# A change to a kernel

A Trainium2 kernel in raw Bass. Each change is traced through the code before it is run; then its result is given, and at the end why.

## The inputs

From the reference program:

~~~python
D_MODEL = 1024
BATCH = 1
SEQ = 256
DEPTH = 2
HEAD_DIM = 64
GROUP_HEADS = 4
GROUP_WIDTH = GROUP_HEADS * HEAD_DIM
N_GROUPS = 4
MIX_WIDTH = N_GROUPS * GROUP_WIDTH
ROPE_THETA = 10000.0
EPS = 1e-6
Q_BLOCK = 128
NEG = -1e30
MLA_Q_RANK = 192
MLA_KV_RANK = 128
MLA_NOPE = 64
MLA_ROPE = 32
MLA_V = 64
MLA_QK = MLA_NOPE + MLA_ROPE
SWA_KV_HEADS = 2
WINDOW = 128
MOBA_BLOCK = 256
MOBA_TOPK = 3
D_FF = 2816
CONV_WIDTH = 3
PLE_DIM = 256
SB_COLS = 3 * GROUP_WIDTH
MLA_COLS = MLA_Q_RANK + MLA_KV_RANK + MLA_ROPE
SWA_COLS = GROUP_WIDTH + 2 * SWA_KV_HEADS * HEAD_DIM
MOBA_COLS = 3 * GROUP_WIDTH
OFF_SB = 0
OFF_MLA = OFF_SB + SB_COLS
OFF_SWA = OFF_MLA + MLA_COLS
OFF_MOBA = OFF_SWA + SWA_COLS
N_IN = OFF_MOBA + MOBA_COLS
kernel_name = 'hybrid_parallel_head_groups_block'
_drawn_inputs = setup_inputs
def setup_inputs(seed: int = 0) -> dict:
    key = jax.random.key(seed)
    ks = jax.random.split(key, 32)
    f32 = jnp.float32
    def nrm(k, shape, fan_in):
        return jax.random.normal(k, shape, f32) * (fan_in ** -0.5)
    def gain(k, shape):
        return 1.0 + 0.05 * jax.random.normal(k, shape, f32)
    L = DEPTH
    return {
        'x': jax.random.normal(ks[0], (BATCH, SEQ, D_MODEL), f32),
        'p': jax.random.normal(ks[1], (DEPTH, BATCH, SEQ, PLE_DIM), f32),
        'positions': jnp.tile(jnp.arange(SEQ, dtype=jnp.int32)[None, :], (BATCH, 1)),
        'attn_norm': gain(ks[2], (L, D_MODEL)),
        'w_in': nrm(ks[3], (L, D_MODEL, N_IN), D_MODEL),
        'mla_q_norm': gain(ks[4], (L, MLA_Q_RANK)),
        'mla_w_uq': nrm(ks[5], (L, MLA_Q_RANK, GROUP_HEADS * MLA_QK), MLA_Q_RANK),
        'mla_kv_norm': gain(ks[6], (L, MLA_KV_RANK)),
        'mla_w_ukv': nrm(ks[7], (L, MLA_KV_RANK, GROUP_HEADS * (MLA_NOPE + MLA_V)), MLA_KV_RANK),
        'mla_q_gain': gain(ks[8], (L, MLA_QK)),
        'mla_k_gain': gain(ks[9], (L, MLA_QK)),
        'swa_q_gain': gain(ks[10], (L, HEAD_DIM)),
        'swa_k_gain': gain(ks[11], (L, HEAD_DIM)),
        'swa_sinks': 0.5 * jax.random.normal(ks[12], (L, GROUP_HEADS), f32),
        'moba_q_gain': gain(ks[13], (L, HEAD_DIM)),
        'moba_k_gain': gain(ks[14], (L, HEAD_DIM)),
        'group_norm': gain(ks[15], (L, MIX_WIDTH)),
        'w_o': nrm(ks[16], (L, MIX_WIDTH, D_MODEL), MIX_WIDTH * 2 * DEPTH),
        'ffn_norm': gain(ks[17], (L, D_MODEL)),
        'w_up': nrm(ks[18], (L, D_MODEL, 2 * D_FF), D_MODEL),
        'conv_w': nrm(ks[19], (L, CONV_WIDTH, 2 * D_FF), CONV_WIDTH),
        'conv_b': 0.01 * jax.random.normal(ks[20], (L, 2 * D_FF), f32),
        'w_down': nrm(ks[21], (L, D_FF, D_MODEL), D_FF * 2 * DEPTH),
        'ple_proj': nrm(ks[22], (L, PLE_DIM, D_MODEL), PLE_DIM * 2 * DEPTH),
        'ple_gate': nrm(ks[23], (L, D_MODEL, D_MODEL), D_MODEL),
    }
def setup_inputs(seed=0):
    import zlib
    import numpy as np
    out = dict(_drawn_inputs(seed))
    spreads = {}
    factors = {'mla_q_norm': 4.667,
     'mla_q_gain': 4.278,
     'mla_k_gain': 4.526,
     'swa_q_gain': 4.066,
     'swa_k_gain': 4.485,
     'swa_sinks': 64.0,
     'moba_q_gain': 4.8,
     'moba_k_gain': 4.567,
     'conv_b': 8.0}
    for name, (base, spread) in spreads.items():
        noise = np.random.default_rng([zlib.crc32(name.encode()), seed]).standard_normal(out[name].shape)
        drawn = base * np.exp(spread * noise) if base else spread * noise
        out[name] = __import__('jax').numpy.asarray(drawn.astype(out[name].dtype))
    for name, factor in factors.items():
        out[name] = (out[name] * factor).astype(out[name].dtype)
    return out
~~~

## The kernel

This version passes the check below. Parts that the changes do not touch are left out, as marked.

~~~python
from contextlib import ExitStack
import numpy as np
import concourse.bass as bass
from concourse import mybir
F32 = mybir.dt.float32
F32R = mybir.dt.float32r
BF16 = mybir.dt.bfloat16
I32 = mybir.dt.int32
ALU = mybir.AluOpType
ACT = mybir.ActivationFunctionType
AX = mybir.AxisListType
P = 128
D = 1024
SEQ = 256
DEPTH = 2
TT = SEQ // P
KT = D // P
H = 4
HD = 64
# ... lines 20 to 23 left out
QR, KVR = 192, 128
NOPE, PE_DIM = 64, 32
QK = NOPE + PE_DIM
# ... lines 27 to 30 left out
OFF_SWA = OFF_MLA + QR + KVR + PE_DIM
OFF_MOBA = OFF_SWA + GW + 2 * 2 * HD
MLA_COLS = QR + KVR + PE_DIM
# ... lines 34 to 36 left out
S_MLAQ, S_MLAK = 256, 256 + QK
S_QN = S_MLAK + QK
S_KVN = S_QN + QR
S_SINK = S_KVN + KVR
S_ALL = S_SINK + H
RING = 3
DEEP = 6
# ... lines 44 to 49 left out
WO_ROWS = [(0, 2), (2, 2), (6, 1), (7, 1), (4, 2)]
GATE_ROWS = [(0, 2), (2, 2), (4, 2), (6, 1), (7, 1)]
U_WO = len(WIN_PARTS)
U_PROJ = U_WO + len(WO_ROWS)
U_FFN = U_PROJ + 1
# ... lines 55 to 60 left out
WHOLE = (M_MLA_A, M_MLA_B, U_PROJ)
# ... lines 62 to 66 left out
U_GATE = U_AFTER + 2
UNITS = U_GATE + len(GATE_ROWS)
assert UNITS % DEEP == 0 and LOOPS * 2 + LOOP_FROM == STEPS
MAGIC = 1.5 * 2.0 ** 23
TWO_PI = [6.28125, 0.0019353071693331003, 1.0253691153482577e-11]
SLOT = 2048
COLS = ([n * w for _, w, _, n in WIN_PARTS] + [n * D for _, n in WO_ROWS]
        + [SLOT] * (U_GATE - U_PROJ) + [n * D for _, n in GATE_ROWS])
assert len(COLS) == UNITS and max(COLS) == SLOT
# ... lines 76 to 92 left out
ST_ALL = _at[0]
GROUP_ORDER = [SB, MLA, MOBA, SWA]
PER_LAYER = {
# ... lines 96 to 102 stand in the diff
    "group_out": 4, "group_sq": 8, "group_done": 4, "sb_z": 3, "sb_abs": 3, "sb_exp": 3,
    "sb_log": 3, "sb_soft": 3, "sp_high": 3, "sp_low": 3, "sb_minus": 3, "sb_probs": 3, "groups_T": 4, "mix_ready": 4, "mix_low": 4,
    "wo_done": 3, "x_mid": 4, "tap2": 4 * STEPS, "tap1": 4 * STEPS, "conv_done": 4 * STEPS,
    "silu": STEPS, "prod": STEPS, "g_high": STEPS, "g_low": STEPS,
    "proj_done": 3, "pp_ready": 4, "down_done": 3, "x_mlp": 4, "gate_ready": 3, "sigmoid": 4, "ple_term": 4,
    "x_done": 4, "tables": 1, "sg_landed": 16, "uq_landed": 16, "uq2_landed": 16,
    "ukv_landed": 16, "conv_landed": 16, "p_landed": 16, "ng_landed": 16,
# ... lines 110 to 112 left out
EVEN_ODD = ((slice(0, HD), slice(0, H, 2)), (slice(HD, P), slice(1, H, 2)))
LOW_HIGH = ((slice(0, HD), slice(0, 2)), (slice(HD, P), slice(2, H)))
PART_BANKS = (5, 4, 6)
PART_COLS = (slice(512, 1024), slice(0, 512), slice(1024, 1536))
PARTS = 3
AT_START, AT_MIDDLE, AT_GATE = (4, 5, 6, 7), (4, 6, 5, 7), (4, 5, 6, 7)
PROJ_BANKS = (4, 6, 5, 7)
def part_heads(order, part):
    if part == 1:
        return slice(0, H)
    heads = order[part:part + 2]
    return slice(H + heads[0], H + heads[1] + 1, heads[1] - heads[0])
def build(nc, x_in, p_cols, positions, w_in, w_uq, w_ukv, attn_cols, norm_gains,
          small_gains, w_o, w_up, conv_cols, w_down, ple_proj, ple_gate, out):
    with ExitStack() as ctx:
        def sb(name, shape, dt=F32):
            return ctx.enter_context(nc.sbuf_tensor(name, shape, dt))
        def sem(name):
            return ctx.enter_context(nc.semaphore(name))
        with nc.sbuf_tensor("raw", [P, DEEP, SLOT], F32) as raw:
            pass
        wl = sb("wl", [P, DEEP, SLOT], F32R)
# ... lines 135 to 152 stand in the diff
        causal = sb("causal", [P, P], BF16)
        above = sb("above", [P, P], BF16)
        neg_tri = sb("neg_tri", [P, P])
# ... lines 156 to 158 left out
        inv_freq = sb("inv_freq", [P, HD // 2])
        pos_i = sb("pos_i", [P, TT], I32)
        pos_f = sb("pos_f", [P, TT])
        rope_c = sb("rope_c", [P, TT, HD])
        rope_s = sb("rope_s", [P, TT, HD])
        rope_c32 = sb("rope_c32", [P, TT, PE_DIM])
        rope_s32 = sb("rope_s32", [P, TT, PE_DIM])
        gc = sb("gc", [P, 4, TT, HD])
# ... lines 167 to 173 stand in the diff
        qk_moba = sb("qk_moba", [P, H + 2, SEQ])
        qk_swa = sb("qk_swa", [P, H + 1, SEQ])
        qk_sb = sb("qk_sb", [P, H + 2, SEQ])
# ... lines 177 to 182 stand in the diff
        pt = sb("pt", [P, 1536])
        st = sb("st", [P, ST_ALL])
        neg_half = sb("neg_half", [P, 16])
        ps = ctx.enter_context(nc.psum_tensor("ps", [P, 8, 512], F32))
# ... lines 187 to 196 stand in the diff
            return (gT_h if high else gT_l)[:, 0] if g == GROUP_ORDER[0] else (
                hT_h if high else hT_l)[:, 2 * g:2 * g + 2, :]
        cv = [pb[:, 0:1024].rearrange("p (a n) -> p a n", a=4),
              pt[:, 0:1024].rearrange("p (a n) -> p a n", a=4)]
        tmp2 = tmp[:].rearrange("p (t n) -> p t n", t=TT)
        raw_landed = [sem(f"raw_landed{n}") for n in range(DEEP)]
# ... lines 203 to 210 left out
        consts_made = sem("consts_made")
# ... lines 212 to 215 left out
        F = {name: sem(name) for name in PER_LAYER}
        block = ctx.enter_context(nc.Block())
        def load_small(eng, layer):
            eng.dma_start(sg[:], small_gains[layer].partition_broadcast(P)
                          ).then_inc(F["sg_landed"], 16)
            eng.dma_start(uq[:, 0, :], w_uq[layer][0:P, :]).then_inc(F["uq_landed"], 16)
            eng.dma_start(uq[0:QR - P, 1, :], w_uq[layer][P:QR, :]
                          ).then_inc(F["uq2_landed"], 16)
            eng.dma_start(ukv[:], w_ukv[layer]).then_inc(F["ukv_landed"], 16)
        def before(layer):
            return {name: layer * count for name, count in PER_LAYER.items()}
        def quarter(i):
            t, half = divmod(i, 2)
            return t, slice(half * 512, (half + 1) * 512)
# ... lines 230 to 233 left out
        def unit_done(eng, layer, u, turn=0):
            eng.wait_ge(w_used, turn * 6 + (layer * UNITS + u + 1 + RING))
        def highs(layer, u):
            return layer * (UNITS - len(WHOLE)) + u + 1 - len(WHOLE) if u >= U_FFN else (
                layer * (UNITS - len(WHOLE)) + LOWS[u + 1])
        def lows(layer, u):
            return layer * LOWS[U_POOL] + LOWS[u + 1]
        def ffn_lows(layer, u):
            return layer * (UNITS - U_POOL) + (u + 1 - U_POOL)
        @block.sync
        def _(sp):
            for t in range(TT):
                sp.dma_start(x[:, t, :], x_in[0, t * P:(t + 1) * P, :]).then_inc(x_landed[t], 16)
            for layer in range(DEPTH):
                base = before(layer)
                def load(src, u, turn=0):
                    slot, k = u % DEEP, src.shape[1]
                    if layer or u >= DEEP:
                        sp.wait_ge(w_used, turn * 6 + (layer * UNITS + u - DEEP + 1 + RING))
                    sp.dma_start(raw[:, slot, 0:COLS[u]].rearrange("p (k n) -> p k n", k=k),
                                 src).then_inc(raw_landed[slot], 16)
# ... lines 255 to 292 left out
        def _(pool):
            for t, v in ((neg_half, -0.5), (ident, 0.0), (causal, 0.0), (above, 0.0),
                         (neg_tri, -1.0), (neg_ones, -1.0)):
                pool.memset(t[:], v).then_inc(consts_made, 1)
            for j in range(HD // 2):
                freq = float(np.float32(ROPE_THETA ** (-2.0 * j / HD)))
                last = pool.memset(inv_freq[:, j:j + 1], freq)
            last.then_inc(consts_made, 1)
            pool.wait_ge(consts_made, 7)
            for t, op, fill, sign in ((ident, ALU.not_equal, 1.0, 1), (causal, ALU.is_ge, NEG, 1),
                                      (above, ALU.is_gt, NEG, -1), (neg_tri, ALU.is_ge, 0.0, 1)):
                pool.affine_select(out=t[:], in_=t[:], compare_op=op, fill=fill, base=0,
                                   pattern=[[-sign, P]], channel_multiplier=sign
                                   ).then_inc(consts_made, 1)
            pool.wait_ge(consts_made, 8)
            pool.tensor_copy(ident_b[:], ident[:]).then_inc(consts_made, 1)
            pool.wait_ge(consts_made, 12)
# ... lines 310 to 319 left out
            for layer in range(DEPTH):
                base = before(layer)
                def low(u, turn=0):
                    slot, n = u % DEEP, COLS[u]
                    pool.wait_ge(h_made, turn * 6 + highs(layer, u))
                    pool.tensor_tensor(wl[:, slot, 0:n], raw[:, slot, 0:n],
                                       wh[:, u % RING, 0:n].bitcast(F32), ALU.subtract
# ... lines 327 to 342 left out
                def heads_root(a, kh, rs, n):
                    m = TT * (H + kh)
                    pool.wait_ge(F["sums_ready"], base["sums_ready"] + n)
                    chained(mean(a, m, HD))
                    chained(inverse_root(a, m))
                    r = stat(a + m, m).rearrange("p (t h) -> p t h", t=TT)
                    query_scale(rs, r[:, :, 0:H], HD)
                for t in range(TT):
                    x_root(0, t)
                if layer == 0:
                    pool.wait_ge(F["roots"], 2)
                    pool.memset(uq[QR - P:P, 1, :], 0.0).then_inc(consts_made, 1)
                    pool.wait_ge(consts_made, 13)
                    for z in (qk_sb, qk_moba, qk_swa):
                        pool.memset(z[:, 0:H, :], 0.0).then_inc(consts_made, 1)
                    pool.wait_ge(consts_made, 16)
                def make_tables():
                    for i, c in enumerate((S_SWAQ, S_SWAK, S_MOBAQ, S_MOBAK)):
                        def gain(a, n):
                            return sg[:, a:a + n].unsqueeze(1).broadcast_to([P, TT, n])
                        for o, table, g in (
                                (gc[:, i], rope_c[:], gain(c, HD)),
# ... lines 365 to 367 left out
                    last.then_inc(F["tables"], 1)
                pool.wait_ge(F["sums_ready"], base["sums_ready"] + 1)
                mean(ST_L, 2, QR)
# ... lines 371 to 380 left out
                chained(mean(ST_M, 16, QK))
                chained(inverse_root(ST_M, 16))
                query_scale(RS_MLA, stat(ST_M + 16, 8).rearrange("p (t h) -> p t h", t=TT), QK)
# ... lines 384 to 395 left out
                for u in range(U_AFTER, UNITS):
# ... lines 397 to 401 left out
        def _(act):
# ... lines 403 to 412 left out
            for layer in range(DEPTH):
                base = before(layer)
                def high(u, turn=0, halves=False):
                    slot, n, c = u % DEEP, COLS[u], 0
                    act.wait_ge(raw_landed[slot],
                                (turn * (6 // DEEP) + (layer * (UNITS // DEEP) + u // DEEP + 1)) * 16)
# ... lines 419 to 421 left out
                    act.wait_ge(w_used, turn * 6 + (layer * UNITS + last + 1 + RING))
                    if halves:
                        c = n // 2
                        act.activation(wh[:, u % RING, 0:c], raw[:, slot, 0:c], ACT.Copy
                                       ).then_inc(F["sbq_high"], 1)
# ... lines 427 to 440 left out
                def copied(dst, src, ready, n, done, **kw):
                    if ready == "unit":
                        unit_done(act, layer, n)
                    else:
                        act.wait_ge(F[ready], base[ready] + n)
                    act.activation(dst, src, ACT.Copy, **kw).then_inc(F[done], 1)
# ... lines 447 to 477 left out
                def junk(t):
                    return lat[:, 768 + t * GW:768 + (t + 1) * GW]
                def group_mix(n):
                    g = GROUP_ORDER[n]
                    copied(mixed(True, g),
# ... lines 483 to 493 left out
                if layer == 0:
                    act.wait_ge(consts_made, 12)
                    for o, t in ((neg_tri_r, neg_tri), (neg_ones_r, neg_ones)):
                        act.activation(o[:], t[:], ACT.Copy).then_inc(signs_made, 1)
                high(M_SB_Q, halves=True)
                act.dma_start(pT[:], p_cols[layer]).then_inc(F["p_landed"], 16)
# ... lines 500 to 504 left out
                for t in range(TT):
                    act.wait_ge(F["pr_ready"], base["pr_ready"] + t + 1)
# ... lines 507 to 515 stand in the diff
                act.dma_start(ng[:], norm_gains[layer, D:3 * D].partition_broadcast(P)
                              ).then_inc(F["ng_landed"], 16)
                for t in range(TT):
                    copied(mq[:, t].rearrange("p h n -> p (h n)"), ps[:, 4 + 2 * t, 0:H * QK],
                           "mla_up", 1 + t, "mla_up_ready")
                    copied(pr[:, 0, t, :], ps[:, 5 + 2 * t, :], "lat_T", 2, "mla_up_ready")
                act.wait_ge(F["mla_up_ready"], base["mla_up_ready"] + 4)
                act.wait_ge(F["sums_ready"], base["sums_ready"] + 1)
                act.activation(rot[:, :, 0:H * QK], mq.rearrange("p t h n -> p t (h n)"),
# ... lines 525 to 533 left out
                for b in range(3):
                    c = slice(b * 512, (b + 1) * 512)
                    act.wait_ge(F["sb_z"], base["sb_z"] + b + 1)
                    act.activation(sb_e[:, c], ps[:, 4 + b, :], ACT.Abs).then_inc(F["sb_abs"], 1)
                for b in range(3):
                    c = slice(b * 512, (b + 1) * 512)
# ... lines 540 to 542 left out
                for b in range(3):
                    c = slice(b * 512, (b + 1) * 512)
# ... lines 545 to 552 left out
                def mT_out(t):
                    for a in range(2):
                        copied(mT[0:QK, a, :, t * P:(t + 1) * P],
                               ps[0:QK, a, :].rearrange("p (k n) -> p k n", k=H),
                               "mla_T", 1 + t, "mT_ready")
                for b in range(3):
                    act.wait_ge(F["sb_soft"], base["sb_soft"] + b + 1)
                    act.activation(sp_h[b], sb_sp[:, b * 512:(b + 1) * 512], ACT.Copy
# ... lines 561 to 566 left out
                for b in range(3):
                    c = slice(b * 512, (b + 1) * 512)
# ... lines 569 to 571 left out
                act.wait_ge(F["moba_qk"], base["moba_qk"] + 1)
# ... lines 573 to 586 left out
                for t in range(TT):
                    for rows, heads in EVEN_ODD:
                        copied(qk_moba[rows, heads, t * P:(t + 1) * P],
                               ps[rows, t, 0:256].rearrange("p (k n) -> p k n", k=2),
                               "moba_T", 1 + t, "mobaT_ready")
                    copied(qk_moba[:, H:H + 2, t * P:(t + 1) * P],
# ... lines 593 to 598 left out
                for t in range(TT):
                    for rows, heads in LOW_HIGH:
                        copied(qk_swa[rows, heads, t * P:(t + 1) * P],
                               ps[rows, 2 + t, 0:256].rearrange("p (k n) -> p k n", k=2),
                               "swa_T", 1 + t, "swaT_ready")
                    copied(qk_swa[:, H, t * P:(t + 1) * P], ps[:, 2 + t, 256:384],
                           "swa_T", 1 + t, "swaT_ready")
                group_squares(1)
# ... lines 607 to 612 stand in the diff
                act.activation(stat(SNK, 8), stat(SNK, 8), ACT.Exp).then_inc(F["sink_exp"], 1)
                group_mix(2)
                high(14)
# ... lines 616 to 618 left out
                def pp_out(n):
                    copied(pp[n], ps[:, PROJ_BANKS[n], :], *(
                        ("proj_done", n + 1) if n < 3 else ("unit", U_PROJ)), "pp_ready")
# ... lines 622 to 630 left out
                def mlp(s, par, this, u, turn=0):
# ... lines 632 to 653 left out
                    act.activation(gT_h[:, par], cv[par][:, 0:2, :], ACT.Copy
# ... lines 655 to 668 left out
                for b in range(4):
# ... lines 670 to 672 left out
                    else:
                        unit_done(act, layer, UNITS - 1)
# ... lines 675 to 680 left out
        def _(pe):
            pe.sem_inc(w_used, RING)
            pe.wait_ge(consts_made, 12)
            for layer in range(DEPTH):
                base = before(layer)
                def unit(u, turn=0):
                    if u in WHOLE:
                        pe.wait_ge(raw_landed[u % DEEP],
# ... lines 689 to 694 left out
                def split_product(dst, a_h, a_l, b_h, b_l, start, stop):
                    pe.matmul(dst, a_h, b_h, start=start, stop=False, skip_group_check=True)
                    pe.matmul(dst, a_h, b_l, start=False, stop=False, skip_group_check=True)
                    return pe.matmul(dst, a_l, b_h, start=False, stop=stop,
                                     skip_group_check=True)
                def project_tile(u, t, banks, col, quarters=None, part=None):
# ... lines 701 to 703 left out
                    for i in part or range(n):
                        k, c, tok = k0 + i, slice(i * w, (i + 1) * w), slice(t * P, (t + 1) * P)
# ... lines 706 to 718 left out
                def project_T(u, bank, columns=range(2), blocks=range(KT), halves=False):
                    slot, high = (u % DEEP, u % RING) if halves else unit(u)
# ... lines 721 to 744 left out
                def wide(u, n, k0, act_h, act_l, first, last, name=None, turn=0):
                    slot, high = unit(u, turn)
                    for b in range(4):
                        t, half = divmod(b, 2)
                        tok = slice(t * P, (t + 1) * P)
# ... lines 750 to 758 left out
                def scores(g, q, k, prev_mask, order=PAIRED):
# ... lines 760 to 767 left out
                    def tile_1(heads, bank):
                        for i, h in enumerate(heads):
                            o = ps[:, bank, i * 256:(i + 1) * 256]
                            pe.matmul(o, q(h)[:, P:SEQ], k(h)[:, 0:SEQ], start=(i == 0),
# ... lines 772 to 790 left out
                def pv(g, v, bank, order=PAIRED):
                    for part in range(PARTS):
                        pe.wait_ge(F["pt_ready"], base["pt_ready"] + PARTS * g + part + 1)
                        if part == 1:
                            for h in range(H):
                                pe.matmul(ps[:, bank, h * HD:(h + 1) * HD],
# ... lines 797 to 799 left out
                        for i, h in enumerate(order[part:part + 2]):
                            for k in range(TT):
                                c = PART_COLS[part].start + i * 256 + k * P
                                mm = pe.matmul(ps[:, bank, 256 + h * HD:256 + (h + 1) * HD],
# ... lines 804 to 821 left out
                pe.wait_ge(F["sbq_low"], base["sbq_low"] + 1)
# ... lines 823 to 828 left out
                for t in range(TT):
                    pe.wait_ge(F["lat_done"], base["lat_done"] + t + 1)
                    for n, (c, w) in enumerate(((0, P), (P, QR - P), (QR, KVR))):
                        mm = pe.transpose(ps[0:w, 4 + t, n * P:(n + 1) * P], pr[:, 0, t, c:c + w],
                                          ident[:])
                    mm.then_inc(F["lat_T"], 1)
# ... lines 835 to 852 stand in the diff
                project(M_MOBA_Q, (2, 3), 0)
                pe.wait_ge(F["mla_up_ready"], base["mla_up_ready"] + 4)
                for b in range(2):
# ... lines 856 to 863 left out
                for i, h in enumerate(PAIRED):
                    o = ps[:, 6, h * P:(h + 1) * P]
                    pe.matmul(o, qk_sb[:, H + h // 2, P:SEQ], qk_sb[:, h, P:SEQ],
# ... lines 867 to 871 left out
                def mla_T(t):
                    for a, src in ((0, mq), (1, mk)):
                        for h in range(H):
                            mm = pe.transpose(ps[0:QK, a, h * P:(h + 1) * P], src[:, t, h, :],
                                              ident[:])
                    mm.then_inc(F["mla_T"], 1)
                pe.wait_ge(F["v_ready"], base["v_ready"] + 2)
                pe.wait_ge(F["mla_qk"], base["mla_qk"] + 2)
                mla_T(0)
                project_tile(M_SWA_Q, 0, (7, 7), 0)
                project_tile(M_SWA_Q, 1, (7, 7), 256)
                pe.wait_ge(F["mT_ready"], base["mT_ready"] + 2)
                mla_T(1)
                pe.wait_ge(signs_made, 2)
                pe.wait_ge(F["sp_low"], base["sp_low"] + 3)
                for b in range(2):
                    for j in range(2):
# ... lines 889 to 893 left out
                        pe.matmul(o, neg_tri_r[:], pt_r[:, i * 256:(i + 1) * 256],
# ... lines 895 to 897 left out
                        mm = pe.matmul(o[:, P:256], neg_ones_r[:],
                                       pt_r[:, 1024 + h * P:1024 + (h + 1) * P], start=False,
# ... lines 900 to 903 left out
                pe.matmul(ps[:, 6, :], neg_tri_r[:], pt_r[:, 1024:1536], start=False, stop=True,
# ... lines 905 to 909 left out
                for t in range(TT):
                    for h in range(H):
                        o = ps[:, 7, t * 256 + h * HD:t * 256 + (h + 1) * HD]
                        c = PAIRED.index(h) * 256 + t * P
                        mm = pe.matmul(o, sb_e[:, c:c + P], v_sb[:, 0, h * HD:(h + 1) * HD],
                                       start=True, stop=(t == 0), skip_group_check=True)
                        if t == 1:
                            mm = pe.matmul(o, sb_e[:, 1024 + h * P:1024 + (h + 1) * P],
                                           v_sb[:, 1, h * HD:(h + 1) * HD], start=False,
# ... lines 919 to 929 left out
                def project_out(n, banks=range(4)):
# ... lines 931 to 933 left out
                    slot, high = unit(U_WO + n)
                    for b in banks:
# ... lines 936 to 938 left out
                        tok = slice(t * P, (t + 1) * P)
                        if last and b == 0:
                            for k, c in enumerate(cols):
                                pe.matmul(ps[:, b, :], act_h[:, k0 % 2 + k, tok], wh[:, high, c],
                                          start=False, stop=False, skip_group_check=True)
                                pe.matmul(ps[:, b, :], act_h[:, k0 % 2 + k, tok], wl[:, slot, c],
                                          start=False, stop=False, skip_group_check=True)
                            pe.wait_ge(F["mix_low"], base["mix_low"] + 4)
                            for k, c in enumerate(cols):
                                mm = pe.matmul(ps[:, b, :], act_l[:, k0 % 2 + k, tok], wh[:, high, c],
                                               start=False, stop=k == m - 1,
                                               skip_group_check=True)
                        else:
                            for k, c in enumerate(cols):
                                mm = split_product(ps[:, b, :], act_h[:, k0 % 2 + k, tok],
                                                   act_l[:, k0 % 2 + k, tok], wh[:, high, c],
                                                   wl[:, slot, c], n == 0 and k == 0,
# ... lines 956 to 960 left out
                pe.wait_ge(F["mT_ready"], base["mT_ready"] + 4)
                scores(0, lambda h: mT[0:QK, 0, h, :], lambda h: mT[0:QK, 1, h, :], None)
                pe.wait_ge(F["moba_qk"], base["moba_qk"] + 1)
# ... lines 964 to 993 left out
                pv(1, lambda h, k: v_moba[:, k, h * HD:(h + 1) * HD], 7)
# ... lines 995 to 1000 left out
                pv(2, lambda h, k: v_swa[:, k, (h // 2) * HD:(h // 2 + 1) * HD], 7,
# ... lines 1002 to 1004 left out
                def project_p(n):
                    slot, _ = unit(U_PROJ)
# ... lines 1007 to 1019 stand in the diff
                pe.wait_ge(F["mix_ready"], base["mix_ready"] + 4)
                project_out(4)
                project_p(2)
                project_p(3)
                x_T(hn, AT_MIDDLE, ("hn_ready", 0), free="pp_ready")
                def up(s, par, u, turn=0, first=False):
                    for half in range(2):
                        slot, high = unit(u + half, turn)
# ... lines 1028 to 1030 left out
                        for j in range(2):
                            o = ps[:, 4 + 2 * par + half, j * 256:(j + 1) * 256]
                            cols = [slice(k * 256 + j * P, k * 256 + (j + 1) * P)
                                    for k in range(KT)]
                            if first and half == 0 and j == 0:
                                pe.wait_ge(F["xT_low"], base["xT_low"] + 5)
                                for k, c in enumerate(cols):
# ... lines 1038 to 1041 left out
                                    pe.matmul(o, wl[:, slot, c], hT_h[:, k, :], start=False,
# ... lines 1043 to 1049 left out
                            for k, c in enumerate(cols):
                                mm = split_product(o, wh[:, high, c], wl[:, slot, c],
# ... lines 1052 to 1072 left out
                slot, high = unit(U_GATE)
                for t in range(TT):
                    tok = slice(t * P, (t + 1) * P)
                    pe.wait_ge(F["xT_high"], base["xT_high"] + 8 + 2 * t + 1)
                    for half in range(2):
                        o = ps[:, 2 * t + half, :]
                        for k in range(GATE_ROWS[0][1]):
                            c = slice(k * D + half * 512, k * D + half * 512 + 512)
                            pe.matmul(o, hT_h[:, k, tok], wh[:, high, c], start=k == 0,
                                      stop=False, skip_group_check=True)
                            pe.matmul(o, hT_h[:, k, tok], wl[:, slot, c], start=False,
# ... lines 1084 to 1093 left out
                def gate(n, t, half):
                    (k0, m), (slot, high), b = GATE_ROWS[n], unit(U_GATE + n), 2 * t + half
                    tok = slice(t * P, (t + 1) * P)
# ... lines 1097 to 1115 left out
        def _(dve):
            tt, stt, ts = dve.tensor_tensor, dve.scalar_tensor_tensor, dve.tensor_scalar
# ... lines 1118 to 1127 left out
            def rope_angles():
                dve.wait_ge(pos_landed, 16)
                rope_chained(dve.tensor_copy(pos_f[:], pos_i[:]))
                dve.wait_ge(consts_made, 7)
# ... lines 1132 to 1165 left out
            for layer in range(DEPTH):
# ... lines 1167 to 1195 left out
                def rotated(kh, name):
                    if kh == H:
                        tt(rot[:], rot[:], tmp2, ALU.add).then_inc(F[name], 1)
# ... lines 1199 to 1207 left out
                def low(u, halves=False):
                    slot, n, c = u % DEEP, COLS[u], 0
                    if halves:
                        c = n // 2
                        dve.wait_ge(F["sbq_high"], base["sbq_high"] + 1)
                        tt(wl[:, slot, 0:c], raw[:, slot, 0:c], wh[:, u % RING, 0:c].bitcast(F32),
                           ALU.subtract).then_inc(F["sbq_low"], 1)
                    dve.wait_ge(h_made, highs(layer, u))
                    tt(wl[:, slot, c:n], raw[:, slot, c:n], wh[:, u % RING, c:n].bitcast(F32),
                       ALU.subtract).then_inc(l_made, 1)
                def group_low(n):
                    g = GROUP_ORDER[n]
                    dve.wait_ge(F["mix_ready"], base["mix_ready"] + n + 1)
                    tt(mixed(False, g), ps[:, 7, :].rearrange("p (k n) -> p k n", k=2),
                       mixed(True, g).bitcast(F32), ALU.subtract).then_inc(F["mix_low"], 1)
# ... lines 1223 to 1237 left out
                def row_max(g, rs, order=PAIRED, sinks=None):
                    if g:
                        dve.wait_ge(F["probs_ready"], base["probs_ready"] + 8 * g)
                    for part in range(PARTS):
# ... lines 1242 to 1259 left out
                        tt(col(SNK), sink, col(MX), ALU.subtract).then_inc(F["sink_arg"], 1)
# ... lines 1261 to 1272 left out
                def divided(n, bank, den, pv_n):
                    dve.wait_ge(F["pv_ready"], base["pv_ready"] + pv_n)
                    chained(dve.reciprocal(stat(RDEN, 8), stat(den, 8)))
                    tt(out_heads(n), ps[:, bank, :].rearrange("p (t h n) -> p t h n", t=TT, h=H),
                       stat(RDEN, 8).rearrange("p (t h) -> p t h", t=TT).unsqueeze(3)
                       .broadcast_to([P, TT, H, HD]), ALU.mult).then_inc(F["group_out"], 1)
# ... lines 1279 to 1305 left out
                for a, c, w in ((ST_L, 0, QR), (ST_L + 2, QR, KVR), (ST_PE, QR + KVR, PE_DIM)):
                    last = dve.tensor_reduce(stat(a, 2), rot[:, :, c:c + w], AX.X, ALU.add)
                sums_made(last, 1)
                def rope32(o, src, scratch, shape):
# ... lines 1310 to 1314 left out
                    tt(one, src, table(rope_c32, 0, PE_DIM), ALU.mult)
                    at = [slice(None)] * (len(shape))
                    for a in range(2):
                        last = tt(two[(*at, slice(a * 16, a * 16 + 16))],
                                  src[(*at, slice(16 - a * 16, 32 - a * 16))],
                                  table(rope_s32, a * 16, 16), ALU.mult)
                    chained(last)
                    return tt(o, one, two, ALU.add)
                kp = tmp[:, 512:576].rearrange("p (t n) -> p t n", t=TT)
                chained(tt(kp, pr[:, 0, :, QR + KVR:MLA_COLS],
                           sg[:, S_MLAK + NOPE:S_MLAK + QK].unsqueeze(1)
# ... lines 1326 to 1330 left out
                for t in range(TT):
                    for j, (c, w, g) in enumerate(((0, QR, S_QN), (QR, KVR, S_KVN))):
                        v = pr[:, 0, t, c:c + w]
                        last = stt(v, v, stat(ST_L + 4 + 2 * j + t), sg[:, g:g + w], ALU.mult,
                                   ALU.mult)
# ... lines 1336 to 1341 stand in the diff
                        rrow[rows].unsqueeze(1).broadcast_to([rows.stop - rows.start, 2, SEQ]),
                        ALU.mult, ALU.mult).then_inc(F["sbT_ready"], 1)
                low(4)
                if layer == 0:
                    dve.wait_ge(consts_made, 16)
                dve.wait_ge(F["rrow_ready"], base["rrow_ready"] + 1)
                unit_done(dve, layer, M_SB_Q)
                for rows, heads in EVEN_ODD:
                    sb_rooted(rows, heads, 2, HD ** -0.5)
                unit_done(dve, layer, M_SB_K)
                sb_rooted(slice(0, P), slice(H, H + 2), 3, 1.0)
                low(5)
                dve.wait_ge(F["squared"], base["squared"] + 5)
                dve.tensor_reduce(stat(ST_M, 8),
                                  rot[:, :, 0:H * QK].rearrange("p t (h n) -> p t h n", n=QK),
# ... lines 1357 to 1361 left out
                chained(tt(q8, q8, sg[:, S_MLAQ:S_MLAQ + QK].unsqueeze(1)
                           .broadcast_to([P, 8, QK]), ALU.mult))
                qpe = mq[:, :, :, NOPE:QK]
                rope32(qpe, qpe, [tmp[:, 512 + 256 * a:768 + 256 * a].rearrange(
                    "p (t h n) -> p t h n", t=TT, h=H) for a in range(2)], [P, TT, H]
                    ).then_inc(F["mla_qk"], 1)
                dve.wait_ge(F["roots"], base["roots"] + 4)
                rk = stat(ST_M + 24, 8).rearrange("p (t h) -> p t h", t=TT)
                chained(tt(mk[:, :, :, 0:NOPE], mkv[:, :, :, 0:NOPE],
                           rk.unsqueeze(3).broadcast_to([P, TT, H, NOPE]), ALU.mult))
                k8 = mk[:].rearrange("p t h n -> p (t h) n")[:, :, 0:NOPE]
                tt(k8, k8, sg[:, S_MLAK:S_MLAK + NOPE].unsqueeze(1).broadcast_to([P, 8, NOPE]),
                   ALU.mult)
                tt(mk[:, :, :, NOPE:QK], kpe[:].unsqueeze(2).broadcast_to([P, TT, H, PE_DIM]),
                   rk.unsqueeze(3).broadcast_to([P, TT, H, PE_DIM]), ALU.mult
                   ).then_inc(F["mla_qk"], 1)
                low(6)
                low(7)
                for b in range(3):
                    c = slice(b * 512, (b + 1) * 512)
# ... lines 1382 to 1386 left out
                dve.wait_ge(F["tables"], base["tables"] + 1)
                rotate(2, 0, H)
                for b in range(3):
                    c = slice(b * 512, (b + 1) * 512)
                    dve.wait_ge(F["sp_high"], base["sp_high"] + b + 1)
                    tt(pt_r[:, c], sb_sp[:, c], sp_h[b].bitcast(F32), ALU.subtract
# ... lines 1393 to 1396 left out
                rotated(H, "moba_qk")
# ... lines 1398 to 1424 left out
                probs_out(2)
                dve.wait_ge(F["probs_ready"], base["probs_ready"] + 24)
                dve.wait_ge(F["sink_exp"], base["sink_exp"] + 1)
# ... lines 1428 to 1433 stand in the diff
                def add_to_x(name, unit, done):
                    for b in range(4):
                        t, c = quarter(b)
# ... lines 1437 to 1440 left out
                        tt(x[:, t, c], x[:, t, c], ps[:, b, :], ALU.add).then_inc(F[done], 1)
                add_to_x("wo_done", U_PROJ - 1, "x_mid")
# ... lines 1443 to 1445 left out
                def mlp(s, par):
                    bank = 4 + 2 * par
                    for tap, name, before in ((1, "tap1", "tap2"), (0, "conv_done", "tap1")):
                        d = 2 - tap
                        for i in range(4):
                            half, j = divmod(i, 2)
                            f = bass.ds(s * 2 + (half * FT + j), 1)
                            o = cv[par][:, i, d:SEQ]
                            dve.wait_ge(F[before], base[before] + s * 4 + (2 * half + 2 if tap else i + 1))
                            stt(o, ps[:, bank + half, j * 256:j * 256 + SEQ - d],
# ... lines 1456 to 1459 left out
                    tt(g, g, cv[par][:, 2:4, :], ALU.mult).then_inc(F["prod"], 1)
                    dve.wait_ge(F["g_high"], base["g_high"] + s + 1)
                    tt(gT_l[:, par], g, gT_h[:, par].bitcast(F32), ALU.subtract
# ... lines 1463 to 1471 left out
                for b in range(4):
                    t, c = quarter(b)
                    dve.wait_ge(F["sigmoid"], base["sigmoid"] + b + 1)
                    tt(hn[:, t, c], pp[b], hn[:, t, c], ALU.mult
                       ).then_inc(F["ple_term"], 1)
                    dve.wait_ge(F["ple_term"], base["ple_term"] + b + 1)
                    tt(x[:, t, c], x[:, t, c], hn[:, t, c], ALU.add).then_inc(F["x_done"], 1)
# ... lines 1479 to 1481 left out
def kernel(x, p, positions, attn_norm, w_in, mla_q_norm, mla_w_uq, mla_kv_norm, mla_w_ukv,
# ... lines 1483 to 1495 left out
    p_cols = a["p"][:, 0].transpose(0, 2, 1).reshape(DEPTH, PLE // P, P, SEQ).transpose(0, 2, 1, 3)
# ... lines 1497 to 1509 left out
~~~

## The check

Each version is built for the chip and then run in the instruction-level simulator with its race detector on. The run must end, and the outputs must be finite and agree with the reference within bounds. A version can fail by a data race, a semaphore race, a deadlock, NaN or inf, wrong values, a read of memory that it has not written, or a refusal by the build. The simulator fills memory that was never written with NaN and refuses most reads of bytes that still belong to an earlier tile.

## Change 1, to the kernel above

~~~diff
--- before.py
+++ after.py
@@ -96,7 +96,7 @@
     "x_squared": 8, "roots": 12, "hn_ready": 4, "xT_ready": 12, "hT_ready": 4, "diag_made": 1, "row_root": 1,
     "xT_high": 12, "xT_low": 12, "pr_ready": 8, "squared": 7, "sums_ready": 4, "ssk_ready": 1,
     "lat_done": 2, "lat_T": 2, "cT_ready": 2, "mla_up": 2, "mla_up_ready": 4, "v_ready": 6,
-    "mla_qk": 2, "mla_T": 2, "mT_ready": 4, "rrow_ready": 1, "sbq_high": 1, "sbq_low": 1, "moba_qk": 1,
+    "mla_qk": 2, "mla_T": 2, "mT_ready": 4, "rrow_ready": 1, "up_high": 2, "up_low": 2, "cT_low": 2, "proj_high": 2, "proj_low": 2, "sbq_high": 1, "sbq_low": 1, "moba_qk": 1,
     "moba_T": 2, "mobaT_ready": 6, "swa_qk": 1, "swa_T": 2, "swaT_ready": 6, "sbT_ready": 3,
     "scores_ready": 9, "softmax_bias": 9, "sink_arg": 3,
     "sink_exp": 1, "probs_ready": 24, "probs_T": 9, "pt_ready": 9, "pv_ready": 4,
@@ -135,18 +135,29 @@
         wh = sb("wh", [P, RING, SLOT], F32R)
         x = sb("x", [P, TT, D])
         hn = sb("hn", [P, TT, D])
+        with nc.sbuf_tensor("proj_h", [P, SLOT], F32R) as proj_h:
+            pass
         hT = sb("hT", [P, KT, SEQ])
         hT_h = sb("hT_h", [P, KT, SEQ], F32R)
         hT_l = sb("hT_l", [P, KT, SEQ], F32R)
         gT_h = sb("gT_h", [P, 2, 2, SEQ], F32R)
         gT_l = sb("gT_l", [P, 2, 2, SEQ], F32R)
+        with nc.sbuf_tensor("pT_l", [P, 2, SEQ], F32R) as pT_l:
+            pass
         pT = sb("pT", [P, 2, SEQ])
+        pT_h = sb("pT_h", [P, 2, SEQ], F32R)
         ng = sb("ng", [P, 2 * D])
         gcol = sb("gcol", [P, DEPTH, KT])
         rrow = sb("rrow", [P, SEQ])
         sg = sb("sg", [P, S_ALL])
+        with nc.sbuf_tensor("uq_l", [P, 2, H * QK], F32R) as uq_l:
+            pass
         uq = sb("uq", [P, 2, H * QK])
+        uq_h = sb("uq_h", [P, 2, H * QK], F32R)
+        with nc.sbuf_tensor("ukv_l", [P, H * 2 * HD], F32R) as ukv_l:
+            pass
         ukv = sb("ukv", [P, H * 2 * HD])
+        ukv_h = sb("ukv_h", [P, H * 2 * HD], F32R)
         conv = sb("conv", [P, 4, 2 * FT])
         ident = sb("ident", [P, P])
         ident_b = sb("ident_b", [P, P], BF16)
@@ -167,7 +178,7 @@
         gs = sb("gs", [P, 4, TT, HD])
         pr = sb("pr", [P, 2, TT, 512])
         rot = sb("rot", [P, TT, 512])
-        lat = sb("lat", [P, 1536])
+        lat = sb("lat", [P, 1280])
         kpe = sb("kpe", [P, TT, PE_DIM])
         tmp = sb("tmp", [P, 1024])
         mT = sb("mT", [P, 2, H, SEQ])
@@ -177,6 +188,8 @@
         v_moba = sb("v_moba", [P, TT, GW])
         v_swa = sb("v_swa", [P, TT, 2 * HD])
         v_sb = sb("v_sb", [P, TT, GW])
+        with nc.sbuf_tensor("pb_r", [P, 1536], F32R) as pb_r:
+            pass
         pb = sb("pb", [P, 1536])
         with nc.sbuf_tensor("pt_r", [P, 1536], F32R) as pt_r:
             pass
@@ -187,10 +200,10 @@
         mk = hT[:].rearrange("p k n -> p (k n)")[:, 0:TT * H * QK].rearrange(
             "p (t h n) -> p t h n", t=TT, h=H)
         mq = lat[:, 0:768].rearrange("p (t h n) -> p t h n", t=TT, h=H)
-        cT = lat[:, 768:1536].rearrange("p (k n) -> p k n", k=3)
         mkv = pr[:, 0].rearrange("p t (h n) -> p t h n", h=H)
         pp = [pr[:, t, half] for t in range(TT) for half in range(2)]
         sb_e, sb_sp = pb, pt
+        cT_h, cT_l = (a[:, 0:768].rearrange("p (k n) -> p k n", k=3) for a in (pb_r, pt_r))
         sp_h = [gT_h[:, 0].rearrange("p k n -> p (k n)"), gT_h[:, 1].rearrange("p k n -> p (k n)"),
                 gT_l[:, 0].rearrange("p k n -> p (k n)")]
         def mixed(high, g):
@@ -507,9 +520,16 @@
                     act.activation(rot[:, t, 0:MLA_COLS], pr[:, 0, t, 0:MLA_COLS], ACT.Square
                                    ).then_inc(F["squared"], 1)
                 high(3)
+                act.wait_ge(F["uq_landed"], base["uq_landed"] + 16)
+                act.wait_ge(F["uq2_landed"], base["uq2_landed"] + 16)
+                act.wait_ge(F["ukv_landed"], base["ukv_landed"] + 16)
+                if layer == 0:
+                    act.wait_ge(consts_made, 13)
+                for o, w in ((uq_h, uq), (ukv_h, ukv)):
+                    act.activation(o[:], w[:], ACT.Copy).then_inc(F["up_high"], 1)
                 high(4)
                 for t in range(TT):
-                    copied(cT[:, :, t * P:(t + 1) * P],
+                    copied(cT_h[:, :, t * P:(t + 1) * P],
                            ps[:, 4 + t, 0:384].rearrange("p (k n) -> p k n", k=3),
                            "lat_T", 1 + t, "cT_ready")
                 high(5)
@@ -607,6 +627,12 @@
                 exps(1, RS_MOBA, DENS[1])
                 group_mix(1)
                 high(13)
+                act.wait_ge(F["p_landed"], base["p_landed"] + 16)
+                act.activation(pT_h[:], pT[:], ACT.Copy).then_inc(F["proj_high"], 1)
+                act.wait_ge(raw_landed[U_PROJ % DEEP],
+                            (layer * (UNITS // DEEP) + U_PROJ // DEEP + 1) * 16)
+                act.activation(proj_h[:], raw[:, U_PROJ % DEEP, :], ACT.Copy
+                               ).then_inc(F["proj_high"], 1)
                 group_squares(2)
                 exps(2, RS_SWA, DENS[2], GROUPED)
                 act.wait_ge(F["sink_arg"], base["sink_arg"] + PARTS)
@@ -835,18 +861,17 @@
                 project_T(M_SB_K, 3, columns=(1,))
                 if layer == 0:
                     pe.wait_ge(consts_made, 16)
-                pe.wait_ge(F["uq_landed"], base["uq_landed"] + 16)
-                pe.wait_ge(F["uq2_landed"], base["uq2_landed"] + 16)
-                pe.wait_ge(F["ukv_landed"], base["ukv_landed"] + 16)
-                pe.wait_ge(F["cT_ready"], base["cT_ready"] + 2)
+                pe.wait_ge(F["up_low"], base["up_low"] + 2)
+                pe.wait_ge(F["cT_low"], base["cT_low"] + 2)
                 pe.wait_ge(F["rrow_ready"], base["rrow_ready"] + 1)
                 for t in range(TT):
                     tok = slice(t * P, (t + 1) * P)
                     o = ps[:, 4 + 2 * t, 0:H * QK]
-                    pe.matmul(o, cT[:, 0, tok], uq[:, 0, :], start=True, stop=False)
-                    pe.matmul(o, cT[:, 1, tok], uq[:, 1, :], start=False, stop=True)
-                    pe.matmul(ps[:, 5 + 2 * t, :], cT[:, 2, tok], ukv[:], start=True, stop=True
-                              ).then_inc(F["mla_up"], 1)
+                    for k in range(2):
+                        split_product(o, cT_h[:, k, tok], cT_l[:, k, tok], uq_h[:, k, :],
+                                      uq_l[:, k, :], k == 0, k == 1)
+                    split_product(ps[:, 5 + 2 * t, :], cT_h[:, 2, tok], cT_l[:, 2, tok],
+                                  ukv_h[:], ukv_l[:], True, True).then_inc(F["mla_up"], 1)
                 pe.wait_ge(F["pr_ready"], base["pr_ready"] + 2)
                 project(M_SB_V, (0, 1), 0)
                 pe.wait_ge(F["sbT_ready"], base["sbT_ready"] + 3)
@@ -1007,13 +1032,15 @@
                     t, half = divmod(n, 2)
                     for k in range(2):
                         c = slice(k * D + half * 512, k * D + half * 512 + 512)
-                        mm = pe.matmul(ps[:, PROJ_BANKS[n], :], pT[:, k, t * P:(t + 1) * P],
-                                       raw[:, slot, c], start=k == 0, stop=k == 1)
+                        tok = slice(t * P, (t + 1) * P)
+                        mm = split_product(ps[:, PROJ_BANKS[n], :], pT_h[:, k, tok],
+                                           pT_l[:, k, tok], proj_h[:, c], wl[:, slot, c],
+                                           k == 0, k == 1)
                     if n < 3:
                         mm.then_inc(F["proj_done"], 1)
                     else:
                         mm.then_inc(w_used, 1)
-                pe.wait_ge(F["p_landed"], base["p_landed"] + 16)
+                pe.wait_ge(F["proj_low"], base["proj_low"] + 2)
                 project_p(0)
                 group_T(3)
                 project_p(1)
@@ -1336,6 +1363,14 @@
                     last.then_inc(F["lat_done"], 1)
                 dve.wait_ge(F["row_root"], base["row_root"] + 1)
                 dve.tensor_copy(rrow[:], ps[:, 7, 256:512]).then_inc(F["rrow_ready"], 1)
+                dve.wait_ge(F["up_high"], base["up_high"] + 2)
+                for o, w, h in ((uq_l, uq, uq_h), (ukv_l, ukv, ukv_h)):
+                    tt(o[:], w[:], h[:].bitcast(F32), ALU.subtract).then_inc(F["up_low"], 1)
+                for t in range(TT):
+                    dve.wait_ge(F["cT_ready"], base["cT_ready"] + t + 1)
+                    tok = slice(t * P, (t + 1) * P)
+                    tt(cT_l[:, :, tok], ps[:, 4 + t, 0:384].rearrange("p (k n) -> p k n", k=3),
+                       cT_h[:, :, tok].bitcast(F32), ALU.subtract).then_inc(F["cT_low"], 1)
                 def sb_rooted(rows, heads, bank, scale):
                     c = ps[rows, bank, :].rearrange("p (k n) -> p k n", k=2)
                     stt(qk_sb[rows, heads, :], c, scale,
@@ -1428,6 +1463,10 @@
                 chained(tt(stat(DENS[2], 8), stat(DENS[2], 8), stat(SNK, 8), ALU.add))
                 divided(3, 7, DENS[2], 4)
                 low(14)
+                dve.wait_ge(F["proj_high"], base["proj_high"] + 2)
+                tt(pT_l[:], pT[:], pT_h[:].bitcast(F32), ALU.subtract).then_inc(F["proj_low"], 1)
+                tt(wl[:, U_PROJ % DEEP, :], raw[:, U_PROJ % DEEP, :], proj_h[:].bitcast(F32),
+                   ALU.subtract).then_inc(F["proj_low"], 1)
                 group_norm(3)
                 group_low(3)
                 low(U_FFN)
~~~

### Trace

1. Hunks in order.
   - `PER_LAYER` gains `up_high`, `up_low`, `cT_low`, `proj_high` and `proj_low`, each 2 per layer.
   - New aliases by open-and-close: `proj_h` over `hT`, `pT_l` over `pT`, `uq_l` over `uq`, `ukv_l` over `ukv`, `pb_r` over `pb`. New storage: `pT_h`, `uq_h`, `ukv_h`.
   - `lat` shrinks from 1536 to 1280 columns. `cT` goes; `cT_h`, `cT_l` are columns 0:768 of `pb_r`, `pt_r`.
   - ScalarE rounds `uq`, `ukv`, banks 4 and 5 (into `cT_h`), `pT`, and raw slot `U_PROJ % DEEP`.
   - TensorE uses `split_product` for the MLA up-projection (banks 4 to 7) and `project_p`, with changed waits.
   - VectorE makes the low parts in place.

2. Alias sizes. `proj_h` is 2048 words and `hT` is 8*256 = 2048. `pT_l` and `pT` are 512, `uq_l` and `uq` 768, `ukv_l` and `ukv` 512, `pb_r` and `pb` 1536. Each closed tensor is followed at once by its equal-sized partner, so the pairs coincide as `raw` and `wl` do.

3. Space. Growth is 2048 + 3072 + 2048 - 1024 = 6144 bytes per partition. Does it fit?
   - `wl` 49152 and `wh` 24576 give 73728. `x`, `hn`, `hT`, `hT_h`, `hT_l` add 40960: 114688. `gT_h`, `gT_l` 8192; `pT`, `pT_h` 4096; `ng` 8192: 135168.
   - `gcol` 64, `rrow` 1024, `sg` 772*4 = 3088: 139344. `uq` pair 6144 and `ukv` pair 4096: 149584. `conv` 704, and about 3.4 KiB of constants with `inv_freq` and positions: about 153760. Rope tables 1536, `gc` and `gs` 4096: 159392.
   - `pr` 8192, `rot` 4096, `lat` 5120, `kpe` 256, `tmp` 4096, `mT` 8192: 189344. `qk_*` 17408, `v_*` 5120, `pb` and `pt` 12288: 224160, plus `st` and 64 bytes for `neg_half`.
   - The Trainium skill gives 224 KiB = 229376 active on trn2, about 208 KiB with the DMA scratch reserved. The earlier total was about 218016 plus `st`, already above 212992, so the full scratch is not deducted here. The room left is about 5.1 KB for `st`, whose `ST_ALL` rests on left-out lines; it would need about 1290 columns to overflow, and the visible users take 2 to 32 columns each. It fits if the limit is the active size. The exact limit is not shown.

4. `lat` at 1280. `mq` takes 0:768; `junk(1)` ends at 768 + 2*256 = 1280. Both fit exactly. No other printed slice goes further.

5. Up weights, high part. ScalarE waits for `uq_landed`, `uq2_landed`, `ukv_landed` at base + 16, and in layer 0 for `consts_made` 13. Are rows 64:128 of `uq[:, 1, :]` written? The pool's memset is the 13th increment: 6 + 1 + 4 + 1 = 12 come first, and 14 to 16 come only after the pool's own wait for 13. So 13 proves the memset. In layer 1 the DMA writes only rows 0:64; rows 64:128 hold layer 0's `uq_l`, which is 0 - 0 = 0. The zero padding survives the alias.

6. Up weights, low part. VectorE waits `up_high` base + 2, then `tt(o[:], w[:], h[:].bitcast(F32), ...)` with `o` exactly on `w`. Both inputs are in SBUF from partition 0, equal shape, so each element is read before its own address is written. TensorE waits `up_low` base + 2. The removed landing waits are carried through ScalarE and VectorE to TensorE. Reloading `uq` for layer 1 had to follow layer 0's TensorE reads, and the new readers all precede those reads. The line that issues it is left out.

7. `cT`. ScalarE's `copied(cT_h[...], "lat_T", 1 + t, "cT_ready")` reads bank 4 + t. VectorE waits `cT_ready` base + t + 1, then reads the same bank. For t = 0 VectorE is on bank 4 while ScalarE may be on bank 5; for t = 1 ScalarE has finished bank 5. The Trainium skill reports a collision for two engines on one bank and quadrant; here the banks differ. TensorE rewrites banks 4 to 7 only after `cT_low` base + 2, with `rrow_ready` kept for bank 7.
   Rows 64:128 of the middle block are not written by the 64-wide transpose. The old copy read those same addresses, and their product met zero rows of `uq`; the high part and the residue now meet zero rows of `uq_h` and `uq_l`. A finite old value still contributes 0.

8. Lifetime of `pb` and `pt` here. Does `sb_e` or `sb_sp` land before TensorE has read `cT_h`, `cT_l`? `sb_e` is written after `sb_z`, which TensorE raises after the MLA matmuls in its program order; the skill says matmuls complete in program order. `sb_sp` comes from `sb_abs` and later stages. The previous layer's `cv` use ends before its `x_done`. Closed on the printed lines.

9. Deadlock at the first site. VectorE now stops for `up_high`, which ScalarE raises after `high(3)`, and for `cT_ready`, after `high(4)` but before `high(5)`. `cT_ready` needs `lat_T`, whose transposes wait on `lat_done`, raised by VectorE before these new lines. TensorE issues them before the up-projection wait. VectorE's `low(4)` still follows, and nothing ahead of it needs `low(4)`. No cycle appears.

10. Flags and legality. `split_product(o, ..., k == 0, k == 1)` clears bits only at its first matmul and stops only at its last. Outputs are 384 and 512 columns, one bank each. Each operand of the new products is F32R, written by ScalarE or VectorE through an F32R name, and their raw FP32 sources are read here only by elementwise instructions.

11. Projection high part. `pT` is read after `p_landed`. The raw wait has the same formula as `high` with turn 0. `U_FFN = U_PROJ + 1`, and `low(14)` stands just before the projection's low part, so `U_PROJ` is read as 15: slot 3, third load, value 48 in layer 0. That load needs unit 9, the last input unit, consumed, and those projections precede the attention outputs ScalarE has already used. The sync lines between loads 14 and 15 are left out.
    `proj_h` overlays `hT`, whose printed user `mk` was last read by `mla_T`, before `mT_ready`. The middle `x_T` is issued after `project_p(3)`. Other uses of `hT` are left out.

12. Projection low part. VectorE waits `proj_high` base + 2, then overwrites `pT` as `pT_l` and raw slot 3 as `wl`. TensorE waits `proj_low` base + 2 before `project_p(0)`. The slot is released by `w_used` at `project_p(3)`, after all readers.

13. Is there a cycle at the second site? VectorE reaches `proj_low` after `divided(3, 7, DENS[2], 4)` and `low(14)`. `low(14)` needs `high(14)`, which follows `group_mix(2)` and needs ring slot 2 free of unit 11. From `project_p(0)` on, TensorE's printed order is `project_p(0)`, `group_T(3)`, `project_p(1)`, then `project_out(4)`. So `group_T(2)` and `project_out(0..3)` lie before the new wait, and unit 11 is `project_out(1)`. VectorE can reach `proj_low` without TensorE passing it. `group_T(3)` needs VectorE's `group_norm(3)`, which comes after. No cycle.

14. Layer 1. All new counts are exactly 2 per layer, so `base` is right. Rewriting `pT_h`, `uq_h`, `ukv_h` follows a full layer of TensorE progress. The pT DMA stays behind `high(M_SB_Q)`.

15. Values. Three F32R products drop only low times low, the scheme already used for other weights.

16. No fault follows from the printed lines. The riskiest new access is `proj_h` over `hT` together with the TensorE wait on `proj_low`; the order `project_p(3)` before `x_T`, and `project_out(0..3)` before `project_p(0)`, closes it. What remains is the SBUF total, some 5 KB below the active size before `st`, and hidden users of `hT`. The forecast is a pass.

Verdict before the run: it passes the check (chance of passing: 80 in 100).

### Result

The version read memory that it had not written, or went out of bounds.

~~~text
RuntimeError: Attempt to read data for sbuf tensor uq (id: 25) accessed memory that's potentially conflicting with
  - uq_l (line 153, 
~~~

## Trying a fix

Step 5 of the trace looked at these bytes and drew the wrong conclusion: "The zero padding survives the alias". The cut message names the reader's tensor, `uq` (id 25), and the conflicting one, `uq_l`, declared at line 153. Rows 64:128 of `uq[:, 1, :]` get `memset` only in layer 0.

~~~diff
--- before.py
+++ after.py
@@ -370,4 +370,6 @@
                         pool.memset(z[:, 0:H, :], 0.0).then_inc(consts_made, 1)
                     pool.wait_ge(consts_made, 16)
+                else:
+                    pool.memset(uq[QR - P:P, 1, :], 0.0).then_inc(consts_made, 1)
                 def make_tables():
                     for i, c in enumerate((S_SWAQ, S_SWAK, S_MOBAQ, S_MOBAK)):
@@ -524,6 +526,5 @@
                 act.wait_ge(F["uq2_landed"], base["uq2_landed"] + 16)
                 act.wait_ge(F["ukv_landed"], base["ukv_landed"] + 16)
-                if layer == 0:
-                    act.wait_ge(consts_made, 13)
+                act.wait_ge(consts_made, 13 + 4 * layer)
                 for o, w in ((uq_h, uq), (ukv_h, ukv)):
                     act.activation(o[:], w[:], ACT.Copy).then_inc(F["up_high"], 1)
~~~

Layer 1 writes the padding through `uq` again, and ScalarE waits for count 17, the first increment after 16, before it reads. The pool's last `low` calls of layer 0 wait for `h_made`, and so behind `w_used` past the up-projection, which orders the new memset after the old reads of `uq_l`. The risks are a left-out increment of `consts_made` and a left-out reader of `hT` after `proj_h`. Both look less likely than a pass. Chance of passing: 77 in 100.

The patched version failed with a data race.

~~~text
RaceCondition: Serialization hazard (Pool instruction with Q7 core 4 writing SBUF partitions 64-79 then Pool instruction with Q7 core 0 writing SBUF partitions 64-79): the earlier instruction is Pool instruction #151 and engine Pool is only synchronized with Pool instructions through #150 when the current instruction issues; two Q7 cores both reading, or both writing, the same 16 SBUF partitions at the same time can corrupt data and hang the Pool engine (seen on trn2 hardware). Make the Pool engine wait for the earlier instruction's completion before it issues the current one.
Earlier instruction:
I-557 :  PL TensorTensor wait:S[pool_step]>=24 out=[dt.float32@st_set+7:[[202, 128], [1, 1]]] in=[dt.float32@st_set+5:[[202, 128], [1, 1]], dt.float32@neg_half_set:[[16, 128], [1, 1]]] op=AluOpType.pow  update:S[roots]++1
Current instruction:
[cut]
~~~

### A second try, on top of the first

The first cause was sound, and the read of `uq` no longer stops the run; its patch fell short, because the memset it added lacks the waits that layer 0 has. The message names Pool instruction #151, which is I-557: a `pow` over 128 partitions that increments `roots`, with core 4 writing partitions 64-79. The current instruction is cut, but it writes the same partitions with core 0. That fits the added `pool.memset(uq[QR - P:P, 1, :], 0.0)`: it starts at partition 64, and the Q7 cores are counted from there. In layer 0, `pool.wait_ge(F["roots"], 2)` precedes it and `pool.wait_ge(consts_made, 13)` follows it. The `else` branch has neither. A repair needs both, at `base["roots"] + 2` and at 17, since the next full-height Pool instruction would otherwise meet the memset in the same way.

~~~diff
--- before.py
+++ after.py
@@ -371,5 +371,7 @@
                     pool.wait_ge(consts_made, 16)
                 else:
+                    pool.wait_ge(F["roots"], base["roots"] + 2)
                     pool.memset(uq[QR - P:P, 1, :], 0.0).then_inc(consts_made, 1)
+                    pool.wait_ge(consts_made, 17)
                 def make_tables():
                     for i, c in enumerate((S_SWAQ, S_SWAK, S_MOBAQ, S_MOBAK)):
~~~

The two `x_root(0, t)` calls bring `roots` to base + 2 in layer 1 as in layer 0, so the memset starts after I-557 completes, and the wait for 17 holds later Pool work until it ends. Both waits are met by the pool's own earlier instructions, so they add no cycle. The risk is a fault later in layer 1 that this stop hid, such as a left-out reader of `hT` after `proj_h`. Chance of passing: 83 in 100.

The patched version passed the check.

The run confirms that the Pool hazard and the refused read are gone; the patched version was not run on a chip. By the code the new memset writes zeros over zeros, so it gives the bytes back to `uq` for the check while the values stay as before. For the refused read it therefore only quiets the check. It adds order: ScalarE waits for the memset in layer 1, and the Pool waits on both sides of it. The wait for 17 was never tested alone. That `roots` rises by 2 from the two `x_root(0, t)` calls, and that no other increment of `consts_made` intervenes, rest partly on left-out lines.

## Why change 1 failed

The rule comes from the check's text: most reads of bytes that still belong to an earlier tile are refused, and here one was, though by the code the bytes are zero. Before the change no printed line gave `uq` a second name, so zeros written once served both layers.

Layer 0's waits around its memset supply it; the memset that the first try added had none. This hazard is real on trn2, unlike the refused read.

On a chip only the checker objects: by the code those bytes hold 0 - 0 = 0, so the layer 1 read returns zeros.

The trace in hindsight. Step 5 is where it went wrong. Its zeros do survive as values; what does not follow is that they may be read under the name `uq`. It saw that in layer 1 "the DMA writes only rows 0:64", and weighed the value of the other rows, not whose bytes they were. The `if layer == 0:` above the memset, set beside the full-width `w[:]` read, shows the refusal before any run.

Step 2 checked only that alias sizes agree; it did not ask for each alias which bytes are rewritten under the old name in layer 1. For `ukv` the printed load covers everything, so among the up-projection weights only the padding was exposed. Step 1's "VectorE makes the low parts in place" does not hold for `cT_l`, which is made from PSUM and `cT_h` into `pt_r`; nothing in the failure turns on it.

Step 3's sums recount correctly: growth 6144 bytes, about 224160 before `st`. Step 16's "No fault follows from the printed lines" rests on step 5 and falls with it.

The first try copied layer 0's memset without the waits printed on both sides of it. The memset starts at partition 64 beside full-height Pool work, so that omission could also be read from the code.

To carry over. When a buffer gains an in-place alias under another name inside a layer loop, list for the next layer which bytes are rewritten under the original name before its first full read; padding zeroed only in layer 0, once the alias has written over it, fails this check at most such reads even if its value is still zero.
